# A change to a kernel

A Trainium2 kernel in Tile for eight cores. Each change is traced through the code before it is run; then its result is given, and at the end why.

## The inputs

From the reference program:

~~~python
D_MODEL = 1024
BATCH = 1
SEQ = 1024
DEPTH = 1
D_SSM = 1024
D_ATTN = 1024
D_MIX = D_SSM + D_ATTN
SSM_HEAD_DIM = 64
SSM_HEADS = D_SSM // SSM_HEAD_DIM
SSM_GROUPS = 2
SSM_HPG = SSM_HEADS // SSM_GROUPS
D_STATE = 128
D_CONV = 5
CHUNK = 128
CONV_CH = D_SSM + 2 * SSM_GROUPS * D_STATE
ATTN_HEAD_DIM = 64
ATTN_HEADS = D_ATTN // ATTN_HEAD_DIM
KV_HEADS = 4
Q_PER_KV = ATTN_HEADS // KV_HEADS
WINDOW = 128
BLK = 128
NUM_BUCKETS = 32
MAX_DISTANCE = 128
MAX_EXACT = 8
EPS = 1e-6
NEG_INF = -1e30
PROJ_SIZES = [
    D_SSM,
    CONV_CH,
    2 * SSM_HEADS,
    ATTN_HEADS * ATTN_HEAD_DIM,
    KV_HEADS * ATTN_HEAD_DIM,
    KV_HEADS * ATTN_HEAD_DIM,
    D_ATTN,
]
D_PROJ = int(sum(PROJ_SIZES))
PROJ_SPLITS = [int(s) for s in np.cumsum(PROJ_SIZES)[:-1]]
kernel_name = "hymba_ssd_swa_bidir_layer"
_drawn_inputs = setup_float32
def setup_float32(seed: int = 0) -> dict:
    key = jax.random.key(0)
    ks = jax.random.split(key, 16)
    f32 = jnp.float32
    x = jax.random.normal(ks[0], (BATCH, SEQ, D_MODEL), f32)
    norm_in_g = 1.0 + 0.02 * jax.random.normal(ks[1], (D_MODEL,), f32)
    w_in = jax.random.normal(ks[2], (D_MODEL, D_PROJ), f32) * D_MODEL ** -0.5
    conv_w = jax.random.normal(ks[3], (D_CONV, CONV_CH), f32) * D_CONV ** -0.5
    conv_b = 0.02 * jax.random.normal(ks[4], (CONV_CH,), f32)
    dt0 = jnp.exp(jax.random.uniform(ks[5], (2, SSM_HEADS), f32,
                                     math.log(1e-3), math.log(1e-1)))
    dt_bias = dt0 + jnp.log(-jnp.expm1(-dt0))
    a_log = jnp.log(jax.random.uniform(ks[6], (2, SSM_HEADS), f32, 1.0, 16.0))
    d_skip = 1.0 + 0.1 * jax.random.normal(ks[7], (SSM_HEADS,), f32)
    ssd_norm_g = 1.0 + 0.02 * jax.random.normal(ks[8], (D_SSM,), f32)
    rel_bias = 0.1 * jax.random.normal(ks[9], (NUM_BUCKETS, ATTN_HEADS), f32)
    sink = 0.5 * jax.random.normal(ks[10], (ATTN_HEADS,), f32)
    attn_norm_g = 1.0 + 0.02 * jax.random.normal(ks[11], (D_ATTN,), f32)
    w_out = jax.random.normal(ks[12], (DEPTH, D_MIX, D_MODEL), f32) * D_MIX ** -0.5
    final_norm_g = 1.0 + 0.02 * jax.random.normal(ks[13], (D_MODEL,), f32)
    return {"x": x, "norm_in_g": norm_in_g, "w_in": w_in, "conv_w": conv_w,
            "conv_b": conv_b, "dt_bias": dt_bias, "a_log": a_log, "d_skip": d_skip,
            "ssd_norm_g": ssd_norm_g, "rel_bias": rel_bias, "sink": sink,
            "attn_norm_g": attn_norm_g, "w_out": w_out, "final_norm_g": final_norm_g}
def setup_float32(seed=0):
    import zlib
    import numpy as np
    out = dict(_drawn_inputs(seed))
    spreads = {}
    factors = {'conv_b': 3.514,
     'ssd_norm_g': 6.181,
     'sink': 8.0,
     'attn_norm_g': 5.653,
     'final_norm_g': 2.738}
    for name, (base, spread) in spreads.items():
        noise = np.random.default_rng([zlib.crc32(name.encode()), seed]).standard_normal(out[name].shape)
        drawn = base * np.exp(spread * noise) if base else spread * noise
        out[name] = __import__('jax').numpy.asarray(drawn.astype(out[name].dtype))
    for name, factor in factors.items():
        out[name] = (out[name] * factor).astype(out[name].dtype)
    return out
def setup_inputs():
    return {k: jnp.asarray(v).astype(jnp.bfloat16) for k, v in setup_float32(0).items()}
~~~

## The kernel

This version passes the check below.

~~~python
import math
import numpy as np
import ml_dtypes
from concourse import mybir
import concourse.bass as bass
BF = mybir.dt.bfloat16
F32 = mybir.dt.float32
ACT = mybir.ActivationFunctionType
ALU = mybir.AluOpType
AX = mybir.AxisListType
ET = mybir.EngineType
GROUPS = [list(range(8))]
EPS = 1e-6
_dbg = None
def dump(name, ap):
    if _dbg is not None:
        _dbg(name, ap)
def input_shard_spec():
    return {}
def _consts():
    t = np.arange(128)
    eye = np.eye(128)
    ule = (t[:, None] <= t[None, :]).astype(np.float32)
    uge = (t[:, None] >= t[None, :]).astype(np.float32)
    sgt = (t[:, None] > t[None, :]).astype(np.float32)
    slt = (t[:, None] < t[None, :]).astype(np.float32)
    ones = np.ones((128, 128), np.float32)
    j = np.arange(512)
    rel = j - 255
    half = 16
    n = np.abs(rel)
    nf = np.maximum(n, 1).astype(np.float32)
    large = 8 + (np.log(nf / np.float32(8)) / np.float32(math.log(16.0)) * np.float32(8)).astype(np.int32)
    large = np.minimum(large, half - 1)
    bucket = (rel > 0).astype(np.int32) * half + np.where(n < 8, n, large)
    oh = np.zeros((128, 512), np.float32)
    inw = n <= 128
    oh[bucket[inw], j[inw]] = 1.0
    oh[32, ~inw] = -1e30
    return np.concatenate([eye, ule, uge, sgt, slt, ones, eye[::-1], oh], axis=1).astype(ml_dtypes.bfloat16)
def _edges():
    e = np.zeros((8, 4), np.float32)
    e[0, 0] = -1e30
    e[7, 1] = -1e30
    e[:, 2] = 1.0
    e[:, 3] = 1.0
    e[0, 2] = 0.0
    e[7, 3] = 0.0
    return e
def kernel(tc, ins, outs):
    nc = tc.nc
    out = outs[0]
    V, S, P, T = nc.vector, nc.scalar, nc.gpsimd, nc.tensor
    cst_d = nc.inline_tensor(_consts(), name="cst_tab")
    edge_d = nc.inline_tensor(_edges(), name="edge_tab")
    vd = nc.dram_tensor("vd_scratch", [16, 512], BF)
    x = ins["x"]
    w_in = ins["w_in"]
    w_out = ins["w_out"]
    with tc.sbuf_pool(name="sb", bufs=1) as sb, tc.psum_pool(name="ps", bufs=1) as ps, \
            tc.manual_schedule(engines={ET.PE, ET.DVE, ET.Activation, ET.Pool, ET.SP}):
        SHARE = {"every": "dg", "Wo0": "Wbc", "Wo1": "Wxs0", "Wo2": "Wxs1", "Wo3": "Wkv", "Sf": "af", "Sb": "ab",
                 "yt00": "Xf", "yt01": "Xb", "yt10": "Xfd", "yt11": "Xbd", "snd2": "snd", "yd": "E", "oat": "x0",
                 "ya": "x2", "zs": "gin", "mine": "xn1", "xn0": "xn1", "xn2": "xs", "gas": "xsD", "t32": "yd", "car": "Wbc"}
        def st(shape, dt, name):
            return sb.tile(shape, dt, name=name, tag=SHARE.get(name, name))
        def pa(name, shape=(128, 512), dt=F32):
            return ps.tile(list(shape), dt, name=name, tag="A", bufs=6)
        def pt(name, shape=(128, 1024), dt=BF):
            return ps.tile(list(shape), dt, name=name, tag="T", bufs=2)
        def evac(out_ap, in_ap, eng):
            if eng == "V":
                V.tensor_copy(out=out_ap, in_=in_ap)
            else:
                S.activation(out_ap, in_ap, ACT.Copy)
        def after(inst, dep, why):
            tc.add_manual_dep(inst.ins, dep.ins.name,
                              mybir.DependencyInfo(mybir.DependencyClass.Sync, mybir.DependencyReason.DATA), reason=why)
        chain = []
        def big(eng, **kw):
            d = eng.dma_start(**kw)
            if len(chain) >= 3:
                after(d, chain[-3], "load window")
            chain.append(d)
            return d
        def wload(name, c0, n):
            t = st([128, 8, n], BF, name)
            for hh in range(2):
                big(nc.sync, out=t[:, hh * 4:(hh + 1) * 4, :],
                    in_=w_in[hh * 512:(hh + 1) * 512, c0:c0 + n].rearrange("(k p) c -> p k c", p=128))
            return t
        cst = st([128, 896], BF, "cst")
        oht = st([33, 512], BF, "oht")
        rb = st([33, 16], BF, "rb")
        cwr = st([6, 1536], BF, "cwr")
        cbr = st([1, 1024], BF, "cbr")
        gro = st([1, 1024], BF, "gro")
        gsm = st([16, 128], BF, "gsm")
        small = st([128, 96], BF, "small")
        cst32 = st([128, 4], F32, "cst32")
        P.memset(cst32[:, 0:1], EPS)
        P.memset(cst32[:, 1:2], 1.0)
        P.memset(rb[:], 1.0)
        EPSC = cst32[:, 0:1]
        ONE32 = cst32[:, 1:2]
        S.preload_act_table_set("natural_log_exp_and_others")
        nc.sync.dma_start(out=cst[:], in_=cst_d[:, 0:896])
        nc.sync.dma_start(out=oht[:], in_=cst_d[0:33, 896:1408])
        nc.sync.dma_start(out=rb[0:32, :], in_=ins["rel_bias"][:, :])
        pid = nc.sync.partition_id()
        offs = [((pid + 7) & 7) * 128, pid * 128, ((pid + 1) & 7) * 128]
        nc.scalar.dma_start(out=gro[:], in_=ins["norm_in_g"][:].unsqueeze(0))
        nc.scalar.dma_start(out=cwr[0:5, :], in_=ins["conv_w"][:, :])
        nc.scalar.dma_start(out=cwr[5:6, :], in_=ins["conv_b"][:].unsqueeze(0))
        nc.scalar.dma_start(out=small[:, 32:64], in_=ins["a_log"][:, :].flatten().partition_broadcast(128))
        X = {}
        for b in (1, 0, 2):
            X[b] = st([128, 1024], BF, f"x{b}")
            nc.sync.dma_start(out=X[b][:], in_=x[0, bass.ds(offs[b], 128), :])
            if b == 1:
                nc.sync.dma_start(out=small[:, 0:32], in_=ins["dt_bias"][:, :].flatten().partition_broadcast(128))
        edge = st([128, 4], F32, "edge")
        nc.sync.dma_start(out=edge[:], in_=edge_d[bass.ds(pid, 1), :].squeeze(0).partition_broadcast(128))
        I = cst[:, 0:128]
        ULE = cst[:, 128:256]
        UGE = cst[:, 256:384]
        SGT = cst[:, 384:512]
        SLT = cst[:, 512:640]
        ONES = cst[:, 640:768]
        FLIP = cst[:, 768:896]
        Wbc = wload("Wbc", 2048, 544)
        nc.sync.dma_start(out=cbr[:], in_=ins["conv_b"][0:1024].unsqueeze(0))
        Wxs = [wload("Wxs0", 1024, 512)]
        nc.sync.dma_start(out=small[:, 64:80], in_=ins["d_skip"][:].partition_broadcast(128))
        nc.sync.dma_start(out=small[:, 80:96], in_=ins["sink"][:].partition_broadcast(128))
        nc.sync.dma_start(out=gsm[0:8, :], in_=ins["ssd_norm_g"][:].rearrange("(k p) -> k p", p=128))
        nc.sync.dma_start(out=gsm[8:16, :], in_=ins["attn_norm_g"][:].rearrange("(k p) -> k p", p=128))
        Wxs.append(wload("Wxs1", 1536, 512))
        Wkv = wload("Wkv", 3616, 512)
        biasT = st([128, 16, 388], BF, "biasT")
        kpad = st([128, 4, 384], BF, "kpad")
        P.memset(kpad[:], 0.0)
        negA = st([128, 32], F32, "negA")
        def rstd_of(dst, ss, n):
            S.activation(dst, ss, ACT.Ln, scale=1.0 / n, bias=EPSC)
            S.activation(dst, dst, ACT.Exp, scale=-0.5)
        gin = st([128, 1024], BF, "gin")
        for i in range(2):
            gb = pa("gb")
            T.matmul(gb[:], ONES[0:1, :], gro[:, i * 512:(i + 1) * 512], start=True, stop=True)
            evac(gin[:, i * 512:(i + 1) * 512], gb[:], "SV"[i])
        cps = pa("cps", (128, 72))
        for t in range(12):
            T.matmul(cps[:, t * 6:(t + 1) * 6], cwr[:, t * 128:(t + 1) * 128], cst[0:6, 0:6], start=True, stop=True)
        cw = st([128, 12, 6], F32, "cw")
        V.tensor_copy(out=cw[:].rearrange("p a b -> p (a b)"), in_=cps[:])
        vps = pa("vps", (16, 512))
        T.matmul(vps[:], rb[:], oht[:], start=True, stop=True)
        vsb = st([16, 512], BF, "vsb")
        evac(vsb[:], vps[:], "V")
        nc.scalar.dma_start(out=vd[:, :], in_=vsb[:])
        warm = pa("warm")
        for i in range(7):
            T.matmul(warm[:], I, cst[:, 0:512], start=True, stop=True)
        dg = st([128, 12, 5, 128], BF, "dg")
        def diag(t, eng):
            if eng == "P":
                P.tensor_tensor(out=dg[:, t, :, :], in0=I.unsqueeze(1).to_broadcast([128, 5, 128]),
                                in1=cw[:, t, 0:5].unsqueeze(2).to_broadcast([128, 5, 128]), op=ALU.mult)
                return
            for k in range(5):
                if eng == "V":
                    V.tensor_scalar(out=dg[:, t, k, :], in0=I, scalar1=cw[:, t, k:k + 1], scalar2=None, op0=ALU.mult)
                else:
                    S.activation(dg[:, t, k, :], I, ACT.Copy, scale=cw[:, t, k:k + 1])
        hT = st([128, 8, 384], BF, "hT")
        junk = st([128, 1024], BF, "junk")
        for t in (10, 11, 0, 1, 2, 3):
            diag(t, "P")
        ssq, rsx, xg = {}, {}, {}
        def sq(b):
            ssq[b] = st([128, 1], F32, f"ss{b}")
            rsx[b] = st([128, 1], F32, f"rs{b}")
            S.activation(junk[:], X[b][:], ACT.Square, accum_out=ssq[b][:])
            rstd_of(rsx[b][:], ssq[b][:], 1024.0)
        diag(8, "V")
        def pre(b):
            xg[b] = st([128, 1024], BF, f"xn{b}")
            V.tensor_tensor(out=xg[b][:], in0=X[b][:], in1=gin[:], op=ALU.mult)
        def post(b):
            if b == 1:
                V.tensor_scalar(out=xg[b][:], in0=xg[b][:], scalar1=rsx[b][:], scalar2=None, op0=ALU.mult)
            else:
                V.tensor_scalar(out=xg[b][:], in0=xg[b][:], scalar1=rsx[b][:], scalar2=edge[:, 2 + b // 2:3 + b // 2],
                                op0=ALU.mult, op1=ALU.mult)
            tp = pt(f"tpx{b}")
            for k in range(8):
                T.transpose(tp[:, k * 128:(k + 1) * 128], xg[b][:, k * 128:(k + 1) * 128], I)
            return tp[:].rearrange("p (k s) -> p k s", k=8)
        def hevac(b, tpv):
            evac(hT[:, 0:4, b * 128:(b + 1) * 128], tpv[:, 0:4, :], "V")
            evac(hT[:, 4:8, b * 128:(b + 1) * 128], tpv[:, 4:8, :], "S")
        SHARE["xn0"] = "xs"
        SHARE["xn2"] = "xn1"
        sq(1)
        pre(1)
        t1 = post(1)
        sq(0)
        S.activation(negA[:], small[:, 32:64], ACT.Exp)
        pre(0)
        hevac(1, t1)
        t0 = post(0)
        sq(2)
        hevac(0, t0)
        pre(2)
        t2 = post(2)
        diag(9, "V")
        hevac(2, t2)
        OWN = slice(128, 256)
        HAL = slice(126, 258)
        dps = pa("dps", (128, 32))
        for k in range(8):
            T.matmul(dps[:], hT[:, k, OWN], Wbc[:, k, 512:544], start=(k == 0), stop=(k == 7))
        u = st([128, 32], F32, "u")
        V.tensor_tensor(out=u[:], in0=dps[:], in1=small[:, 0:32], op=ALU.add)
        nu = st([128, 32], F32, "nu")
        V.scalar_tensor_tensor(out=nu[:], in0=u[:], scalar=-1.0, in1=u[:], op0=ALU.mult, op1=ALU.min)
        eu = st([128, 32], F32, "eu")
        S.activation(eu[:], nu[:], ACT.Exp)
        lu = st([128, 32], F32, "lu")
        S.activation(lu[:], eu[:], ACT.Ln, bias=ONE32)
        dt = st([128, 32], F32, "dt")
        V.scalar_tensor_tensor(out=dt[:], in0=u[:], scalar=0.0, in1=lu[:], op0=ALU.max, op1=ALU.add)
        a = st([128, 32], BF, "a")
        V.scalar_tensor_tensor(out=a[:], in0=dt[:], scalar=-1.0, in1=negA[:], op0=ALU.mult, op1=ALU.mult)
        xpre = st([128, 12, 132], BF, "xpre")
        def proj_pre(tiles, wt, c0, eng):
            pp = pa("pp_pre", (128, 3 * 132))
            n = len(tiles)
            for i, t in enumerate(tiles):
                for k in range(8):
                    T.matmul(pp[:, i * 132:(i + 1) * 132], wt[:, k, c0 + i * 128:c0 + (i + 1) * 128], hT[:, k, HAL],
                             start=(k == 0), stop=(k == 7))
            evac(xpre[:, tiles[0]:tiles[0] + n, :].rearrange("p a b -> p (a b)"), pp[:, 0:n * 132], eng)
        bc = st([128, 4, 128], BF, "bc")
        def conv_bc(i):
            pc = pa("pc", (128, 128))
            for k in range(5):
                T.matmul(pc[:], dg[:, 8 + i, k, :], xpre[:, 8 + i, k:k + 128], start=(k == 0), stop=(k == 4))
            S.activation(bc[:, i, :], pc[:], ACT.Silu, bias=cw[:, 8 + i, 5:6])
        xs = st([128, 1024], BF, "xs")
        def conv_xs(hf):
            pc = pa("pcx")
            T.matmul(pc[:], ONES[0:1, :], cbr[:, hf * 512:(hf + 1) * 512], start=True, stop=False)
            for t in range(4):
                for k in range(5):
                    T.matmul(pc[:, t * 128:(t + 1) * 128], xpre[:, hf * 4 + t, k:k + 128], dg[:, hf * 4 + t, k, :],
                             start=False, stop=(k == 4 and t == 3))
            S.activation(xs[:, hf * 512:(hf + 1) * 512], pc[:], ACT.Silu)
        proj_pre([8, 9], Wbc, 0, "V")
        proj_pre([10, 11], Wbc, 256, "V")
        cps2 = pa("cps2", (128, 96))
        T.matmul(cps2[:, 0:16], ULE, a[:, 0:16], start=True, stop=True)
        T.matmul(cps2[:, 16:32], UGE, a[:, 16:32], start=True, stop=True)
        T.matmul(cps2[:, 32:64], ONES, a[:], start=True, stop=True)
        T.matmul(cps2[:, 64:80], SGT, a[:, 0:16], start=True, stop=True)
        T.matmul(cps2[:, 80:96], SLT, a[:, 16:32], start=True, stop=True)
        ecs = st([128, 96], F32, "ecs")
        S.activation(ecs[:], cps2[:], ACT.Exp)
        S.preload_act_table_set("silu_and_others")
        wd = st([128, 32], F32, "wd")
        V.tensor_tensor(out=wd[:], in0=dt[:], in1=ecs[:, 64:96], op=ALU.mult)
        for t in (4, 5, 6, 7):
            diag(t, "V")
        af = st([128, 16, 128], BF, "af")
        ab = st([128, 16, 128], BF, "ab")
        def bc128(o, c, m, q, eng):
            hs = slice(q * 8, (q + 1) * 8)
            eng.tensor_tensor(out=o[:, hs, :], in0=a[:, c + q * 8:c + (q + 1) * 8].unsqueeze(2).to_broadcast([128, 8, 128]),
                              in1=m.unsqueeze(1).to_broadcast([128, 8, 128]), op=ALU.mult)
        for q in range(2):
            bc128(af, 0, ULE, q, P)
            bc128(ab, 16, UGE, q, P)
        snd = st([128, 8, 264], BF, "snd")
        cdv = ecs[:, 32:64].rearrange("p (r d h) -> p d r h", r=2, d=8)
        shi = snd[:, :, 256:260].rearrange("p d (r h) -> p d r h", r=2)
        slo = snd[:, :, 260:264].rearrange("p d (r h) -> p d r h", r=2)
        P.tensor_copy(out=shi, in_=cdv)
        P.tensor_tensor(out=slo, in0=cdv, in1=shi, op=ALU.subtract)
        Wq = [wload(f"Wq{i}", 2592 + 512 * i, 512) for i in range(2)]
        for hh in range(2):
            big(nc.sync, out=biasT[:, hh * 8:(hh + 1) * 8, 0:384], in_=bass.AP(vd, hh * 8 * 512, [[1, 128], [512, 8], [1, 384]]))
        Wga = [wload(f"Wga{i}", 4128 + 512 * i, 512) for i in range(2)]
        Wz = [wload(f"Wz{i}", 512 * i, 512) for i in range(2)]
        for i in range(4):
            conv_bc(i)
        proj_pre([0, 1, 2], Wxs[0], 0, "V")
        proj_pre([3], Wxs[0], 384, "S")
        cbp = pa("cbp", (128, 256))
        for g in range(2):
            T.matmul(cbp[:, g * 128:(g + 1) * 128], bc[:, g, :], bc[:, 2 + g, :], start=True, stop=True)
        tpb = pt("tpb", (128, 256))
        for g in range(2):
            T.transpose(tpb[:, g * 128:(g + 1) * 128], bc[:, g, :], I)
        conv_xs(0)
        Bsn = st([128, 2, 128], BF, "Bsn")
        V.tensor_copy(out=Bsn[:].rearrange("p a b -> p (a b)"), in_=tpb[:])
        cbf = st([128, 2, 128], BF, "cbf")
        cbb = st([128, 2, 128], BF, "cbb")
        cbv = cbp[:].rearrange("p (g l) -> p g l", g=2)
        V.tensor_tensor(out=cbf[:], in0=cbv, in1=ULE.unsqueeze(1).to_broadcast([128, 2, 128]), op=ALU.mult)
        V.tensor_tensor(out=cbb[:], in0=cbv, in1=UGE.unsqueeze(1).to_broadcast([128, 2, 128]), op=ALU.mult)
        xs3 = xs[:].rearrange("p (h d) -> p h d", h=16)
        Xf = st([128, 16, 64], BF, "Xf")
        Xb = st([128, 16, 64], BF, "Xb")
        xsD = st([128, 16, 64], BF, "xsD")
        Xfd = st([128, 16, 64], BF, "Xfd")
        Xbd = st([128, 16, 64], BF, "Xbd")
        def xmul(o, w, c, g, eng):
            hs = slice(g * 8, (g + 1) * 8)
            eng.tensor_tensor(out=o[:, hs, :], in0=xs3[:, hs, :],
                              in1=w[:, c + g * 8:c + (g + 1) * 8].unsqueeze(2).to_broadcast([128, 8, 64]), op=ALU.mult)
        def state(g):
            for di, Xd in ((0, Xfd), (1, Xbd)):
                sp = pa("sp")
                T.matmul(sp[:], Bsn[:, g, :], Xd[:, g * 8:(g + 1) * 8, :].rearrange("p a b -> p (a b)"), start=True, stop=True)
                evac(snd[:, g * 4:(g + 1) * 4, di * 128:(di + 1) * 128], sp[:].rearrange("p (d f) -> p d f", d=4), "VS"[di])
        xmul(Xfd, wd, 0, 0, V)
        xmul(Xbd, wd, 16, 0, V)
        proj_pre([4, 5, 6], Wxs[1], 0, "V")
        proj_pre([7], Wxs[1], 384, "S")
        state(0)
        conv_xs(1)
        S.preload_act_table_set("natural_log_exp_and_others")
        xmul(Xfd, wd, 0, 1, V)
        xmul(Xbd, wd, 16, 1, V)
        for hf in range(2):
            kp = pa("kp", (128, 384))
            for k in range(8):
                T.matmul(kp[:], Wkv[:, k, hf * 128:(hf + 1) * 128], hT[:, k, :], start=(k == 0), stop=(k == 7))
            evac(kpad[0:64, hf * 2, :], kp[0:64, :], "S")
            evac(kpad[64:128, hf * 2 + 1, :], kp[64:128, :], "V")
            if hf == 0:
                state(1)
        E = st([128, 16, 128], BF, "E")
        rcv = st([128, 8, 264], BF, "rcv")
        with tc.collective(replica_groups=GROUPS, shared_outs=[rcv[:]], sems=1) as cc:
            (recv,) = cc.sems
            inc = cc.remote_dma_broadcast_einops(rcv[:], snd[:], remote_sem=recv, rearrange="R p S f -> S p R f")
            xmul(Xf, dt, 0, 0, P)
            xmul(Xb, dt, 16, 0, P)
            xmul(Xf, dt, 0, 1, P)
            cc.wait_inc(recv, inc, acquire=[rcv[:]])
        rdec = st([128, 8, 4], F32, "rdec")
        P.tensor_tensor(out=rdec[:, :, 0:2], in0=rcv[:, :, 256:258], in1=rcv[:, :, 260:262], op=ALU.add)
        P.tensor_tensor(out=rdec[:, ::-1, 2:4], in0=rcv[:, :, 258:260], in1=rcv[:, :, 262:264], op=ALU.add)
        xmul(Xb, dt, 16, 1, P)
        vv = st([128, 3, 256], BF, "vv")
        for b in range(3):
            vp = pa("vp", (128, 256))
            for k in range(8):
                T.matmul(vp[:], hT[:, k, b * 128:(b + 1) * 128], Wkv[:, k, 256:512], start=(k == 0), stop=(k == 7))
            evac(vv[:, b, :], vp[:], "SVS"[b])
        for q in range(4):
            gp = pa("gp")
            T.matmul(gp[:], SGT, af[:, q * 4:(q + 1) * 4, :].rearrange("p a b -> p (a b)"), start=True, stop=False)
            T.matmul(gp[:], SLT, ab[:, q * 4:(q + 1) * 4, :].rearrange("p a b -> p (a b)"), start=False, stop=True)
            S.activation(E[:, q * 4:(q + 1) * 4, :].rearrange("p a b -> p (a b)"), gp[:], ACT.Exp)
        Sf = st([128, 16, 128], BF, "Sf")
        Sb = st([128, 16, 128], BF, "Sb")
        for g in range(2):
            hs = slice(g * 8, (g + 1) * 8)
            V.tensor_tensor(out=Sf[:, hs, :], in0=E[:, hs, :], in1=cbf[:, g, :].unsqueeze(1).to_broadcast([128, 8, 128]), op=ALU.mult)
            V.tensor_tensor(out=Sb[:, hs, :], in0=E[:, hs, :], in1=cbb[:, g, :].unsqueeze(1).to_broadcast([128, 8, 128]), op=ALU.mult)
        snd2 = st([128, 8, 256], BF, "snd2")
        car = st([128, 8, 4, 64], F32, "car")
        P.memset(car[:, 0], 0.0)
        rfl = rcv[:]
        for stp in range(7):
            cf, cb_ = stp, 7 - stp
            inc_ = bass.AP(rfl.tensor, rfl.offset + cf * 264, [list(rfl.ap[0]), [(cb_ - cf) * 264 + 128, 2], [1, 128]])
            nxt = car[:, stp + 1].rearrange("p (r h) d -> p r (h d)", r=2)
            if stp == 0:
                P.tensor_copy(out=nxt, in_=inc_)
                continue
            P.tensor_tensor(out=car[:, stp + 1], in0=car[:, stp], in1=rdec[:, stp, :].unsqueeze(2).to_broadcast([128, 4, 64]), op=ALU.mult)
            P.tensor_tensor(out=nxt, in0=nxt, in1=inc_, op=ALU.add)
        qT = st([128, 8, 128], BF, "qT")
        def qproj(hf):
            qp = pa("qp")
            for j in range(4):
                for k in range(8):
                    T.matmul(qp[:, j * 128:(j + 1) * 128], Wq[hf][:, k, j * 128:(j + 1) * 128], hT[:, k, OWN], start=(k == 0), stop=(k == 7))
            qv = qp[:].rearrange("p (a m s) -> p a m s", a=2, m=2)
            for e in range(2):
                for aa in range(2):
                    o_ = qT[aa * 64:(aa + 1) * 64, hf * 4:(hf + 1) * 4, :].rearrange("p (m e) s -> p e m s", e=2)[:, e]
                    i_ = qv[e * 64:(e + 1) * 64, aa]
                    if e == aa:
                        V.tensor_scalar(out=o_, in0=i_, scalar1=0.125, scalar2=None, op0=ALU.mult)
                    else:
                        S.activation(o_, i_, ACT.Copy, scale=0.125)
        qproj(0)
        qproj(1)
        Wo = []
        for i in range(4):
            t = st([128, 4, 1024], BF, f"Wo{i}")
            r0 = ((i + 2) % 4) * 512
            for hh in range(2):
                big(nc.sync, out=t[:, hh * 2:(hh + 1) * 2, :], in_=w_out[0, r0 + hh * 256:r0 + (hh + 1) * 256, :].rearrange("(k p) c -> p k c", p=128))
            Wo.append(t)
        gfin = st([128, 1024], BF, "gfin")
        nc.sync.dma_start(out=gfin[:], in_=ins["final_norm_g"][:].partition_broadcast(128))
        V.tensor_copy(out=biasT[:, :, 384:385], in_=small[:, 80:96].unsqueeze(2))
        for hh in range(2):
            hs = slice(hh * 8, (hh + 1) * 8)
            V.tensor_scalar(out=biasT[:, hs, 0:128], in0=biasT[:, hs, 0:128], scalar1=edge[:, 0:1], scalar2=None, op0=ALU.add)
            V.tensor_scalar(out=biasT[:, hs, 256:384], in0=biasT[:, hs, 256:384], scalar1=edge[:, 1:2], scalar2=None, op0=ALU.add)
        nm = st([128, 16], F32, "nm")
        den = st([128, 16], F32, "den")
        oat = st([128, 16, 64], BF, "oat")
        heads = [(hf, j, aa) for hf in range(2) for j in range(4) for aa in range(2)]
        SP, PB, PT_, OP = {}, {}, {}, {}
        def hid(i):
            hf, j, aa = heads[i]
            return hf * 8 + aa * 4 + j
        def a_scores(i):
            hf, j, aa = heads[i]
            h = hid(i)
            SP[i] = pa("sps", (128, 388))
            T.matmul(SP[i][:, 0:385], FLIP, biasT[:, h, 0:385], start=True, stop=False)
            T.matmul(SP[i][:, 0:384], qT[:, hf * 4 + j, :], kpad[:, hf * 2 + aa, :], start=False, stop=True)
            V.tensor_reduce(out=nm[:, h:h + 1], in_=SP[i][:, 0:385], axis=AX.X, op=ALU.max, negate=True)
        def a_exp(i):
            h = hid(i)
            PB[i] = sb.tile([128, 388], BF, name="pb", tag="pb", bufs=3)
            S.activation(PB[i][:, 0:385], SP[i][:, 0:385], ACT.Exp, bias=nm[:, h:h + 1], accum_out=den[:, h:h + 1])
        def a_tr(i):
            tpp = pt("tpp", (128, 384))
            for b in range(3):
                T.transpose(tpp[:, b * 128:(b + 1) * 128], PB[i][:, b * 128:(b + 1) * 128], I)
            PT_[i] = sb.tile([128, 384], BF, name="pT", tag="pT", bufs=3)
            evac(PT_[i][:], tpp[:], "VS"[i % 2])
        rd = st([128, 16], F32, "rd")
        def a_pv(i):
            hf, j, aa = heads[i]
            h = hid(i)
            if i % 8 == 0:
                OP[hf] = pa("op_")
            kv = hf * 2 + aa
            for b in range(3):
                T.matmul(OP[hf][:, (h % 8) * 64:(h % 8 + 1) * 64], PT_[i][:, b * 128:(b + 1) * 128], vv[:, b, kv * 64:(kv + 1) * 64],
                         start=(b == 0), stop=(b == 2))
            if i % 8 == 7:
                hs = slice(hf * 8, (hf + 1) * 8)
                V.reciprocal(out=rd[:, hs], in_=den[:, hs])
                V.tensor_tensor(out=oat[:, hs, :], in0=OP[hf][:].rearrange("p (h d) -> p h d", h=8),
                                in1=rd[:, hs].unsqueeze(2).to_broadcast([128, 8, 64]), op=ALU.mult)
        yd = st([128, 1024], F32, "yd")
        def y_diag(g):
            yp = pa("yp")
            T.matmul(yp[:], I, xsD[:, g * 8:(g + 1) * 8, :].rearrange("p a b -> p (a b)"), start=True, stop=False)
            for h in range(8):
                T.matmul(yp[:, h * 64:(h + 1) * 64], Sf[:, g * 8 + h, :], Xf[:, g * 8 + h, :], start=False, stop=False)
                T.matmul(yp[:, h * 64:(h + 1) * 64], Sb[:, g * 8 + h, :], Xb[:, g * 8 + h, :], start=False, stop=(h == 7))
            evac(yd[:, g * 512:(g + 1) * 512], yp[:], "S")
        rcv2 = st([128, 8, 256], BF, "rcv2")
        r2v = rcv2[:].rearrange("p c (d f) -> p c d f", d=2)
        def y_off(g):
            tmp = []
            for di in range(2):
                yo = pa("yo")
                T.matmul(yo[:].rearrange("p (c f) -> p c f", c=4), bc[:, 2 + g, :], r2v[:, g * 4:(g + 1) * 4, di, :], start=True, stop=True)
                tt = st([128, 8, 64], F32, f"yt{g}{di}")
                V.tensor_tensor(out=tt[:], in0=yo[:].rearrange("p (h d) -> p h d", h=8),
                                in1=ecs[:, di * 16 + g * 8:di * 16 + g * 8 + 8].unsqueeze(2).to_broadcast([128, 8, 64]), op=ALU.mult)
                tmp.append(tt[:].rearrange("p a b -> p (a b)"))
            sl = slice(g * 512, (g + 1) * 512)
            P.tensor_tensor(out=tmp[1], in0=tmp[1], in1=yd[:, sl], op=ALU.add)
            P.tensor_tensor(out=yd[:, sl], in0=tmp[0], in1=tmp[1], op=ALU.add)
        gcol = st([128, 16], F32, "gcol")
        zs = st([128, 1024], BF, "zs")
        gas = st([128, 1024], BF, "gas")
        def gate(dst, W, i):
            zp = pa("zp")
            for k in range(8):
                T.matmul(zp[:], hT[:, k, OWN], W[i][:, k, :], start=(k == 0), stop=(k == 7))
            return zp
        def silu(dst, i, zp):
            S.activation(dst[:, i * 512:(i + 1) * 512], zp[:], ACT.Silu)
        def a2a2():
            S.activation(snd2[:, :, 0:128].rearrange("p c (h d) -> p c h d", h=2), car[:, :, 0:2, :], ACT.Copy)
            S.activation(snd2[:, ::-1, 128:256].rearrange("p c (h d) -> p c h d", h=2), car[:, :, 2:4, :], ACT.Copy)
            with tc.collective(replica_groups=GROUPS, shared_outs=[rcv2[:]], sems=1) as cc:
                (recv,) = cc.sems
                inc = cc.remote_dma_broadcast_einops(rcv2[:], snd2[:], remote_sem=recv, rearrange="R p S f -> S p R f")
                xmul(xsD, small, 64, 0, P)
                xmul(xsD, small, 64, 1, P)
                cc.wait_inc(recv, inc, acquire=[rcv2[:]])
        for i in range(19):
            if i == 4:
                a2a2()
            if i < 16:
                a_scores(i)
            if 1 <= i < 17:
                a_exp(i - 1)
            if 2 <= i < 18:
                a_tr(i - 2)
            if i >= 3:
                a_pv(i - 3)
            if i == 9:
                y_diag(0)
            if i == 11:
                y_diag(1)
            if i == 14:
                y_off(0)
            if i == 16:
                y_off(1)
        S.preload_act_table_set("silu_and_others")
        T_g = [gate(gas, Wga, 0), gate(gas, Wga, 1)]
        silu(gas, 0, T_g[0])
        silu(gas, 1, T_g[1])
        ya = st([128, 1024], BF, "ya")
        V.tensor_tensor(out=ya[:], in0=oat[:].rearrange("p a b -> p (a b)"), in1=gas[:], op=ALU.mult)
        gps = pa("gps", (128, 16))
        T.matmul(gps[:], gsm[:], cst[0:16, 0:16], start=True, stop=True)
        V.tensor_copy(out=gcol[:], in_=gps[:])
        T_z = [gate(zs, Wz, 0), gate(zs, Wz, 1)]
        silu(zs, 0, T_z[0])
        silu(zs, 1, T_z[1])
        S.preload_act_table_set("natural_log_exp_and_others")
        ssa = st([128, 1], F32, "ssa")
        S.activation(junk[:], ya[:], ACT.Square, accum_out=ssa[:])
        ys = st([128, 1024], BF, "ys")
        sss = st([128, 2], F32, "sss")
        for g in range(2):
            sl = slice(g * 512, (g + 1) * 512)
            V.tensor_tensor(out=ys[:, sl], in0=yd[:, sl], in1=zs[:, sl], op=ALU.mult)
            S.activation(junk[:, sl], ys[:, sl], ACT.Square, accum_out=sss[:, g:g + 1])
        ra = st([128, 1], F32, "ra")
        rstd_of(ra[:], ssa[:], 1024.0)
        rs_ = st([128, 2], F32, "rs_")
        rstd_of(rs_[:], sss[:], 512.0)
        V.tensor_scalar(out=ya[:], in0=ya[:], scalar1=ra[:], scalar2=None, op0=ALU.mult)
        for g in range(2):
            sl = slice(g * 512, (g + 1) * 512)
            V.tensor_scalar(out=ys[:, sl], in0=ys[:, sl], scalar1=rs_[:, g:g + 1], scalar2=None, op0=ALU.mult)
        oacc = [pa(f"oacc{i}") for i in range(2)]
        for i in range(2):
            T.matmul(oacc[i][:], I, X[1][:, i * 512:(i + 1) * 512], start=True, stop=False)
        yT = {}
        for which, y in ((1, ya), (0, ys)):
            tp = pt("tpy")
            for k in range(8):
                T.transpose(tp[:, k * 128:(k + 1) * 128], y[:, k * 128:(k + 1) * 128], I)
            yT[which] = st([128, 8, 128], BF, f"yT{which}")
            for hh in range(2):
                ks = slice(hh * 4, (hh + 1) * 4)
                V.tensor_tensor(out=yT[which][:, ks, :], in0=tp[:].rearrange("p (k s) -> p k s", k=8)[:, ks, :],
                                in1=gcol[:, which * 8 + hh * 4:which * 8 + hh * 4 + 4].unsqueeze(2).to_broadcast([128, 4, 128]), op=ALU.mult)
        for j in range(8):
            which = 1 if j < 4 else 0
            for i in range(2):
                for kk in (2 * j, 2 * j + 1):
                    T.matmul(oacc[i][:], yT[which][:, kk % 8, :], Wo[kk // 4][:, kk % 4, i * 512:(i + 1) * 512],
                             start=False, stop=(kk == 15))
        fs = st([128, 2], F32, "fs")
        fr = st([128, 1], F32, "fr")
        t32 = st([128, 1024], F32, "t32")
        mine = st([128, 1024], BF, "mine")
        for i in range(2):
            sl = slice(i * 512, (i + 1) * 512)
            S.activation(junk[:, sl], oacc[i][:], ACT.Square, accum_out=fs[:, i:i + 1])
            V.tensor_tensor(out=t32[:, sl], in0=oacc[i][:], in1=gfin[:, sl], op=ALU.mult)
        V.tensor_tensor(out=fr[:], in0=fs[:, 0:1], in1=fs[:, 1:2], op=ALU.add)
        rstd_of(fr[:], fr[:], 1024.0)
        V.tensor_scalar(out=mine[:, 0:512], in0=t32[:, 0:512], scalar1=fr[:], scalar2=None, op0=ALU.mult)
        S.activation(mine[:, 512:1024], t32[:, 512:1024], ACT.Copy, scale=fr[:])
        every = st([128, 8, 1024], BF, "every")
        with tc.collective(replica_groups=GROUPS, shared_outs=[every[:]], sems=1) as cc:
            (recv,) = cc.sems
            inc = cc.remote_dma_broadcast_einops(every[:], mine[:], remote_sem=recv, repeat="R p f -> S p R f")
            cc.wait_inc(recv, inc, acquire=[every[:]])
        nc.sync.dma_start(out=out[0].rearrange("(r p) f -> p r f", p=128), in_=every[:])
~~~

## The check

Each version is built for the chip and then run in the instruction-level simulator with its race detector on. The run must end, and the outputs must be finite and agree with the reference within bounds. A version can fail by a data race, a semaphore race, a deadlock, NaN or inf, wrong values, a read of memory that it has not written, or a refusal by the build. The simulator fills memory that was never written with NaN and refuses most reads of bytes that still belong to an earlier tile. Tile gives a tile its slot at its first write; tiles of one tag take their slots in the order in which the code first writes them, while other ready work may be reordered; a deadlock over slots is found when the kernel is built. The race detector takes semaphore waits and drains, with what follows from them, as order. Queue order serves between TensorE's matmuls and transposes, except in the row-tile case below; on another engine it does not order a compute instruction's write after an earlier compute instruction's read, whatever the distance. It also counts as data races, when nothing orders them, two engines on one PSUM bank and 32-partition quadrant, reads included; two matmuls from different row tiles of one tiling mode into one bank and quadrant; and two Pool instructions in which different Q7 cores both read or both write the same 16 partitions, the cores being counted from each operand's start partition. A wait on an engine's compute instruction covers its earlier compute instructions. Most reads of SBUF or PSUM bytes last written under another tensor's name are refused, padding included.

## Change 1, to the kernel above

~~~diff
--- before.py
+++ after.py
@@ -59,9 +59,9 @@
     w_out = ins["w_out"]
     with tc.sbuf_pool(name="sb", bufs=1) as sb, tc.psum_pool(name="ps", bufs=1) as ps, \
             tc.manual_schedule(engines={ET.PE, ET.DVE, ET.Activation, ET.Pool, ET.SP}):
-        SHARE = {"every": "dg", "Wo0": "Wbc", "Wo1": "Wxs0", "Wo2": "Wxs1", "Wo3": "Wkv", "Sf": "af", "Sb": "ab",
+        SHARE = {"every": "dg", "Wo0": "Wbc", "Wo1": "Wxs0", "Wo2": "Wxs1", "Wo3": "Wga0", "Sf": "af", "Sb": "ab",
                  "yt00": "Xf", "yt01": "Xb", "yt10": "Xfd", "yt11": "Xbd", "snd2": "snd", "yd": "E", "oat": "x0",
-                 "ya": "x2", "zs": "gin", "mine": "xn1", "xn0": "xn1", "xn2": "xs", "gas": "xsD", "t32": "yd", "car": "Wbc"}
+                 "zs": "gin", "mine": "xn1", "xn0": "xn1", "xn2": "xs", "gas": "x2", "t32": "yd", "car": "Wz0"}
         def st(shape, dt, name):
             return sb.tile(shape, dt, name=name, tag=SHARE.get(name, name))
         def pa(name, shape=(128, 512), dt=F32):
@@ -136,7 +136,6 @@
         nc.sync.dma_start(out=gsm[0:8, :], in_=ins["ssd_norm_g"][:].rearrange("(k p) -> k p", p=128))
         nc.sync.dma_start(out=gsm[8:16, :], in_=ins["attn_norm_g"][:].rearrange("(k p) -> k p", p=128))
         Wxs.append(wload("Wxs1", 1536, 512))
-        Wkv = wload("Wkv", 3616, 512)
         biasT = st([128, 16, 388], BF, "biasT")
         kpad = st([128, 4, 384], BF, "kpad")
         P.memset(kpad[:], 0.0)
@@ -287,11 +286,12 @@
         slo = snd[:, :, 260:264].rearrange("p d (r h) -> p d r h", r=2)
         P.tensor_copy(out=shi, in_=cdv)
         P.tensor_tensor(out=slo, in0=cdv, in1=shi, op=ALU.subtract)
+        Wz = [wload(f"Wz{i}", 512 * i, 512) for i in range(2)]
+        Wga = [wload(f"Wga{i}", 4128 + 512 * i, 512) for i in range(2)]
+        Wkv = wload("Wkv", 3616, 512)
         Wq = [wload(f"Wq{i}", 2592 + 512 * i, 512) for i in range(2)]
         for hh in range(2):
             big(nc.sync, out=biasT[:, hh * 8:(hh + 1) * 8, 0:384], in_=bass.AP(vd, hh * 8 * 512, [[1, 128], [512, 8], [1, 384]]))
-        Wga = [wload(f"Wga{i}", 4128 + 512 * i, 512) for i in range(2)]
-        Wz = [wload(f"Wz{i}", 512 * i, 512) for i in range(2)]
         for i in range(4):
             conv_bc(i)
         proj_pre([0, 1, 2], Wxs[0], 0, "V")
@@ -331,30 +331,46 @@
         proj_pre([7], Wxs[1], 384, "S")
         state(0)
         conv_xs(1)
-        S.preload_act_table_set("natural_log_exp_and_others")
+        zs = st([128, 1024], BF, "zs")
+        gas = st([128, 1024], BF, "gas")
+        def gate(dst, W, i):
+            zp = pa("zp")
+            for k in range(8):
+                T.matmul(zp[:], hT[:, k, OWN], W[i][:, k, :], start=(k == 0), stop=(k == 7))
+            S.activation(dst[:, i * 512:(i + 1) * 512], zp[:], ACT.Silu)
         xmul(Xfd, wd, 0, 1, V)
         xmul(Xbd, wd, 16, 1, V)
+        xmul(Xf, dt, 0, 0, P)
+        xmul(Xb, dt, 16, 0, P)
+        xmul(xsD, small, 64, 0, P)
+        gate(zs, Wz, 0)
+        state(1)
+        E = st([128, 16, 128], BF, "E")
+        rcv = st([128, 8, 264], BF, "rcv")
+        with tc.collective(replica_groups=GROUPS, shared_outs=[rcv[:]], sems=1) as cc:
+            (recv,) = cc.sems
+            inc = cc.remote_dma_broadcast_einops(rcv[:], snd[:], remote_sem=recv, rearrange="R p S f -> S p R f")
+            xmul(Xf, dt, 0, 1, P)
+            xmul(Xb, dt, 16, 1, P)
+            xmul(xsD, small, 64, 1, P)
+            cc.wait_inc(recv, inc, acquire=[rcv[:]])
+        rdec = st([128, 8, 4], F32, "rdec")
+        P.tensor_tensor(out=rdec[:, :, 0:2], in0=rcv[:, :, 256:258], in1=rcv[:, :, 260:262], op=ALU.add)
+        P.tensor_tensor(out=rdec[:, ::-1, 2:4], in0=rcv[:, :, 258:260], in1=rcv[:, :, 262:264], op=ALU.add)
+        gate(zs, Wz, 1)
+        gate(gas, Wga, 0)
+        gate(gas, Wga, 1)
+        S.preload_act_table_set("natural_log_exp_and_others")
+        gps = pa("gps", (128, 16))
+        T.matmul(gps[:], gsm[:], cst[0:16, 0:16], start=True, stop=True)
+        gcol = st([128, 16], F32, "gcol")
+        V.tensor_copy(out=gcol[:], in_=gps[:])
         for hf in range(2):
             kp = pa("kp", (128, 384))
             for k in range(8):
                 T.matmul(kp[:], Wkv[:, k, hf * 128:(hf + 1) * 128], hT[:, k, :], start=(k == 0), stop=(k == 7))
             evac(kpad[0:64, hf * 2, :], kp[0:64, :], "S")
             evac(kpad[64:128, hf * 2 + 1, :], kp[64:128, :], "V")
-            if hf == 0:
-                state(1)
-        E = st([128, 16, 128], BF, "E")
-        rcv = st([128, 8, 264], BF, "rcv")
-        with tc.collective(replica_groups=GROUPS, shared_outs=[rcv[:]], sems=1) as cc:
-            (recv,) = cc.sems
-            inc = cc.remote_dma_broadcast_einops(rcv[:], snd[:], remote_sem=recv, rearrange="R p S f -> S p R f")
-            xmul(Xf, dt, 0, 0, P)
-            xmul(Xb, dt, 16, 0, P)
-            xmul(Xf, dt, 0, 1, P)
-            cc.wait_inc(recv, inc, acquire=[rcv[:]])
-        rdec = st([128, 8, 4], F32, "rdec")
-        P.tensor_tensor(out=rdec[:, :, 0:2], in0=rcv[:, :, 256:258], in1=rcv[:, :, 260:262], op=ALU.add)
-        P.tensor_tensor(out=rdec[:, ::-1, 2:4], in0=rcv[:, :, 258:260], in1=rcv[:, :, 262:264], op=ALU.add)
-        xmul(Xb, dt, 16, 1, P)
         vv = st([128, 3, 256], BF, "vv")
         for b in range(3):
             vp = pa("vp", (128, 256))
@@ -405,7 +421,7 @@
         Wo = []
         for i in range(4):
             t = st([128, 4, 1024], BF, f"Wo{i}")
-            r0 = ((i + 2) % 4) * 512
+            r0 = i * 512
             for hh in range(2):
                 big(nc.sync, out=t[:, hh * 2:(hh + 1) * 2, :], in_=w_out[0, r0 + hh * 256:r0 + (hh + 1) * 256, :].rearrange("(k p) c -> p k c", p=128))
             Wo.append(t)
@@ -433,13 +449,13 @@
             V.tensor_reduce(out=nm[:, h:h + 1], in_=SP[i][:, 0:385], axis=AX.X, op=ALU.max, negate=True)
         def a_exp(i):
             h = hid(i)
-            PB[i] = sb.tile([128, 388], BF, name="pb", tag="pb", bufs=3)
+            PB[i] = sb.tile([128, 388], BF, name="pb", tag="pb", bufs=4)
             S.activation(PB[i][:, 0:385], SP[i][:, 0:385], ACT.Exp, bias=nm[:, h:h + 1], accum_out=den[:, h:h + 1])
         def a_tr(i):
             tpp = pt("tpp", (128, 384))
             for b in range(3):
                 T.transpose(tpp[:, b * 128:(b + 1) * 128], PB[i][:, b * 128:(b + 1) * 128], I)
-            PT_[i] = sb.tile([128, 384], BF, name="pT", tag="pT", bufs=3)
+            PT_[i] = sb.tile([128, 384], BF, name="pT", tag="pT", bufs=4)
             evac(PT_[i][:], tpp[:], "VS"[i % 2])
         rd = st([128, 16], F32, "rd")
         def a_pv(i):
@@ -478,78 +494,24 @@
             sl = slice(g * 512, (g + 1) * 512)
             P.tensor_tensor(out=tmp[1], in0=tmp[1], in1=yd[:, sl], op=ALU.add)
             P.tensor_tensor(out=yd[:, sl], in0=tmp[0], in1=tmp[1], op=ALU.add)
-        gcol = st([128, 16], F32, "gcol")
-        zs = st([128, 1024], BF, "zs")
-        gas = st([128, 1024], BF, "gas")
-        def gate(dst, W, i):
-            zp = pa("zp")
-            for k in range(8):
-                T.matmul(zp[:], hT[:, k, OWN], W[i][:, k, :], start=(k == 0), stop=(k == 7))
-            return zp
-        def silu(dst, i, zp):
-            S.activation(dst[:, i * 512:(i + 1) * 512], zp[:], ACT.Silu)
-        def a2a2():
-            S.activation(snd2[:, :, 0:128].rearrange("p c (h d) -> p c h d", h=2), car[:, :, 0:2, :], ACT.Copy)
-            S.activation(snd2[:, ::-1, 128:256].rearrange("p c (h d) -> p c h d", h=2), car[:, :, 2:4, :], ACT.Copy)
-            with tc.collective(replica_groups=GROUPS, shared_outs=[rcv2[:]], sems=1) as cc:
-                (recv,) = cc.sems
-                inc = cc.remote_dma_broadcast_einops(rcv2[:], snd2[:], remote_sem=recv, rearrange="R p S f -> S p R f")
-                xmul(xsD, small, 64, 0, P)
-                xmul(xsD, small, 64, 1, P)
-                cc.wait_inc(recv, inc, acquire=[rcv2[:]])
-        for i in range(19):
-            if i == 4:
-                a2a2()
-            if i < 16:
-                a_scores(i)
-            if 1 <= i < 17:
-                a_exp(i - 1)
-            if 2 <= i < 18:
-                a_tr(i - 2)
-            if i >= 3:
-                a_pv(i - 3)
-            if i == 9:
-                y_diag(0)
-            if i == 11:
-                y_diag(1)
-            if i == 14:
-                y_off(0)
-            if i == 16:
-                y_off(1)
-        S.preload_act_table_set("silu_and_others")
-        T_g = [gate(gas, Wga, 0), gate(gas, Wga, 1)]
-        silu(gas, 0, T_g[0])
-        silu(gas, 1, T_g[1])
-        ya = st([128, 1024], BF, "ya")
-        V.tensor_tensor(out=ya[:], in0=oat[:].rearrange("p a b -> p (a b)"), in1=gas[:], op=ALU.mult)
-        gps = pa("gps", (128, 16))
-        T.matmul(gps[:], gsm[:], cst[0:16, 0:16], start=True, stop=True)
-        V.tensor_copy(out=gcol[:], in_=gps[:])
-        T_z = [gate(zs, Wz, 0), gate(zs, Wz, 1)]
-        silu(zs, 0, T_z[0])
-        silu(zs, 1, T_z[1])
-        S.preload_act_table_set("natural_log_exp_and_others")
-        ssa = st([128, 1], F32, "ssa")
-        S.activation(junk[:], ya[:], ACT.Square, accum_out=ssa[:])
+        ssa = st([128, 2], F32, "ssa")
+        ya = oat[:].rearrange("p a b -> p (a b)")
+        def a_gate(hf):
+            sl = slice(hf * 512, (hf + 1) * 512)
+            V.tensor_tensor(out=ya[:, sl], in0=ya[:, sl], in1=gas[:, sl], op=ALU.mult)
+            S.activation(junk[:, sl], ya[:, sl], ACT.Square, accum_out=ssa[:, hf:hf + 1])
         ys = st([128, 1024], BF, "ys")
         sss = st([128, 2], F32, "sss")
-        for g in range(2):
+        rs_ = st([128, 2], F32, "rs_")
+        def y_gate(g):
             sl = slice(g * 512, (g + 1) * 512)
             V.tensor_tensor(out=ys[:, sl], in0=yd[:, sl], in1=zs[:, sl], op=ALU.mult)
             S.activation(junk[:, sl], ys[:, sl], ACT.Square, accum_out=sss[:, g:g + 1])
-        ra = st([128, 1], F32, "ra")
-        rstd_of(ra[:], ssa[:], 1024.0)
-        rs_ = st([128, 2], F32, "rs_")
-        rstd_of(rs_[:], sss[:], 512.0)
-        V.tensor_scalar(out=ya[:], in0=ya[:], scalar1=ra[:], scalar2=None, op0=ALU.mult)
-        for g in range(2):
-            sl = slice(g * 512, (g + 1) * 512)
+            rstd_of(rs_[:, g:g + 1], sss[:, g:g + 1], 512.0)
             V.tensor_scalar(out=ys[:, sl], in0=ys[:, sl], scalar1=rs_[:, g:g + 1], scalar2=None, op0=ALU.mult)
-        oacc = [pa(f"oacc{i}") for i in range(2)]
-        for i in range(2):
-            T.matmul(oacc[i][:], I, X[1][:, i * 512:(i + 1) * 512], start=True, stop=False)
         yT = {}
-        for which, y in ((1, ya), (0, ys)):
+        oacc = []
+        def o_tr(which, y):
             tp = pt("tpy")
             for k in range(8):
                 T.transpose(tp[:, k * 128:(k + 1) * 128], y[:, k * 128:(k + 1) * 128], I)
@@ -558,12 +520,59 @@
                 ks = slice(hh * 4, (hh + 1) * 4)
                 V.tensor_tensor(out=yT[which][:, ks, :], in0=tp[:].rearrange("p (k s) -> p k s", k=8)[:, ks, :],
                                 in1=gcol[:, which * 8 + hh * 4:which * 8 + hh * 4 + 4].unsqueeze(2).to_broadcast([128, 4, 128]), op=ALU.mult)
-        for j in range(8):
-            which = 1 if j < 4 else 0
+        def o_x():
+            oacc.extend([pa("oacc0"), pa("oacc1")])
             for i in range(2):
-                for kk in (2 * j, 2 * j + 1):
-                    T.matmul(oacc[i][:], yT[which][:, kk % 8, :], Wo[kk // 4][:, kk % 4, i * 512:(i + 1) * 512],
-                             start=False, stop=(kk == 15))
+                T.matmul(oacc[i][:], I, X[1][:, i * 512:(i + 1) * 512], start=True, stop=False)
+        def o_mm(js):
+            for j in js:
+                which = 0 if j < 4 else 1
+                for i in range(2):
+                    for kk in (2 * j, 2 * j + 1):
+                        T.matmul(oacc[i][:], yT[which][:, kk % 8, :], Wo[kk // 4][:, kk % 4, i * 512:(i + 1) * 512],
+                                 start=False, stop=(kk == 15))
+        def a2a2():
+            S.activation(snd2[:, :, 0:128].rearrange("p c (h d) -> p c h d", h=2), car[:, :, 0:2, :], ACT.Copy)
+            S.activation(snd2[:, ::-1, 128:256].rearrange("p c (h d) -> p c h d", h=2), car[:, :, 2:4, :], ACT.Copy)
+            with tc.collective(replica_groups=GROUPS, shared_outs=[rcv2[:]], sems=1) as cc:
+                (recv,) = cc.sems
+                inc = cc.remote_dma_broadcast_einops(rcv2[:], snd2[:], remote_sem=recv, rearrange="R p S f -> S p R f")
+                cc.wait_inc(recv, inc, acquire=[rcv2[:]])
+        L1, L2, L3 = 1, 3, 5
+        for i in range(16 + L3):
+            if i == 3:
+                a2a2()
+            if i < 16:
+                a_scores(i)
+            if L1 <= i < 16 + L1:
+                a_exp(i - L1)
+            if L2 <= i < 16 + L2:
+                a_tr(i - L2)
+            if i >= L3:
+                a_pv(i - L3)
+                if (i - L3) % 8 == 7:
+                    a_gate((i - L3) // 8)
+            if i == 1:
+                y_diag(0)
+            if i == 2:
+                y_diag(1)
+            if i == 7:
+                y_off(0)
+            if i == 9:
+                y_off(1)
+            if i == 11:
+                y_gate(0)
+            if i == 13:
+                y_gate(1)
+        o_tr(0, ys)
+        o_x()
+        o_mm(range(0, 4))
+        ra = st([128, 1], F32, "ra")
+        V.tensor_tensor(out=ra[:], in0=ssa[:, 0:1], in1=ssa[:, 1:2], op=ALU.add)
+        rstd_of(ra[:], ra[:], 1024.0)
+        V.tensor_scalar(out=ya, in0=ya, scalar1=ra[:], scalar2=None, op0=ALU.mult)
+        o_tr(1, ya)
+        o_mm(range(4, 8))
         fs = st([128, 2], F32, "fs")
         fr = st([128, 1], F32, "fr")
         t32 = st([128, 1024], F32, "t32")
~~~

### Trace

1. The diff, hunk by hunk.
 - SHARE: Wo3 moves to tag Wga0, `gas` to x2 and `car` to Wz0. `ya` loses its tile.
 - `Wkv` load moves later. The load order becomes Wz, Wga, Wkv, Wq, biasT.
 - Gates for `zs` and `gas` move ahead of attention, with Silu inside `gate`. All `Xf`, `Xb`, `xsD` products move to before or inside collective 1. `gps`/`gcol` move earlier, and `state(1)` leaves the kp loop.
 - `r0 = i * 512` for Wo.
 - pb and pT get 4 buffers.
 - `ya` becomes a view of `oat`, `ssa` becomes [128,2], and `a_gate`, `y_gate`, `o_tr`, `o_x`, `o_mm` are added.
 - The loop runs 21 trips with lags 1, 3, 5, and `a2a2` at i=3 has no xmuls in its body.

2. Does `car` in Wz0 destroy weights still needed? Wz0 is 8*512*2 = 8192 B, and `car` is 8*4*64*4 = 8192 B. The only reader is `gate(zs, Wz, 0)`, traced before `P.memset(car[:, 0], 0.0)`. The memset waits for those PE reads through the slot release. PE needs nothing from `car` to get there, so no cycle forms. Wz1 shares with nobody.

3. Wo3 in Wga0: 4*1024*2 = 8192 B, equal sizes. `gate(gas, Wga, 0)` precedes the Wo loads in the code. SP stalls at Wo3 until PE has done that gate. The gate needs Wga0 (loaded earlier on SP), hT and a bank. Wo0 now follows Wbc directly, whose readers are `dps` and `proj_pre`. These close.

4. `gas` in x2: X[2] is read by `sq(2)` and `pre(2)`, both long before the first Silu into `gas`. `zs` in gin: `pre(2)` is gin's last reader, also earlier. `oat` in x0: X[0] is finished. X[1] has its own tag and is still intact for `o_x`.

5. Does SBUF still fit? Only pb (776 padded to 800) and pT (768) grow, but the total is near the limit, so it is added in bytes with 32 B padding.
 - cst through cst32: 10496. Three x: 6144. edge: 32. Sum 16672.
 - Wbc 8704, Wxs 16384, Wkv 8192: 49952.
 - biasT 12416, kpad 3072, negA 128, gin 2048, cw 288, vsb 1024: 68928.
 - dg/every 16384, hT 6144, junk 2048, ss/rs 192, xn1 2048, xs 2048: 97792.
 - u to dt 640, a 64, xpre 3168, bc 1024, ecs 384, wd 128: 103200.
 - af, ab 8192, snd 4224, Wq, Wga, Wz 49152: 164768.
 - Bsn, cbf, cbb 1536, four X products 8192, xsD 2048, E 4096, rcv 4224, rdec 128: 184992.
 - vv 1536, qT 2048, gfin 2048, nm/den/rd 192: 190816.
 - pb 3200, pT 3072, rcv2 4096, gcol 64, four small 128, ys 2048, yT 4096, fs/fr 64, t32 4096: 211680.
 By the Trainium skill's SBUF page the usable size is about 208 KiB. The margin is about 1,200 B, so it fits, narrowly.

6. Score pipeline. At i=0 only `a_scores(0)` runs. At i=1, `a_exp(0)`. At i=3, `a_tr(0)`. At i=5, `a_pv(0)`. At i=12, `a_pv(7)` then `a_gate(0)`. At i=18, `a_tr(15)`. At i=20, `a_pv(15)` then `a_gate(1)`. In trip i, `a_exp(i-1)` precedes `a_tr(i-3)`, so three pb are live. Likewise pT i-3, i-4, i-5 are live. Four buffers cover both.

7. Can the six A banks deadlock? At i=7 the live tiles are sps6, sps7, OP[0] and two `yo`: five. At i=12 the first sps and OP[0] are held, with OP[1] starting at i=13. If slots rotated strictly, OP[0] would block a later sps; in the passing loop six sps tiles (4 to 9) follow OP[0], which ends at i=10, so a strict rotation would already block there. Slots therefore come from a free pool. Every release depends on work traced earlier. T has two banks and each `tpp` is evacuated in its own trip.

8. `y_diag(0)` at i=1 reads `xsD`, `Xf`, `Xb`, `Sf`, `Sb`. Pool wrote both halves of `xsD`, `Xf` and `Xb` before or inside collective 1, after `conv_xs(1)`. Vector wrote `Sf` and `Sb` before the loop. `yd` takes E's slot after those Vector reads. `yt00` and `yt01` take Xf and Xb at i=7, after both `y_diag` calls (i=1, 2). `yt10` and `yt11` take Xfd and Xbd, last read by `state(1)`.

9. Collective 1: `snd` is complete, since `state(0)`, `state(1)` and shi/slo all precede it. `state(1)` reads Xfd/Xbd group 1, written by the two `xmul` calls just above. PE runs `gate(zs, Wz, 0)` first, which waits only for a load that depends on no collective.

10. `a2a2` at i=3: Scalar waits for Pool's `car` chain, which waits for collective 1; Pool then sends. Does the lost body of xmuls take an ordering with it? Their output `xsD` is now written earlier, and `cc.wait_inc(recv, inc, acquire=[rcv2[:]])` still stands before `y_off(0)` at i=7. snd2 reuses snd under the same slot release.

11. `y_gate(0)` at i=11 reads `yd` half 0 after `y_off(0)`; `y_gate(1)` at 13 follows `y_off(1)` at 9. `rs_[:, g]` comes from `sss[:, g]` with n=512, as before. `a_gate(hf)` covers columns hf*512 onwards, exactly heads hf*8 to hf*8+7, whose `den` is complete. `ssa` columns are added and divided by 1024: the same mean.

12. Output indices: j=0..3 gives kk=0..7, Wo[0] and Wo[1] (rows 0 to 1023, the SSM rows), with yT[0] and gcol 0:8 from ssd_norm_g. j=4..7 gives kk=8..15, Wo[2] and Wo[3], with yT[1] and gcol 8:16. The changed `r0` and the swapped `which` agree. kk=15 stops.

13. Accumulation bits: `o_x` opens each oacc bank with start=True on all 512 columns, and no other start falls in those banks before kk=15. `o_tr` goes to T banks. The PSUM page's warning about a second first_mm in one bank is not triggered; OP groups in one bank run one after another.

14. Activation sets: all Silu calls precede the preload back to natural_log_exp; Exp, Ln, Square and Copy follow. Names: `gate` uses OWN and hT, both defined earlier; `silu` and `T_g` have no remaining use. `gcol` is written before `o_tr`. Operands are legal: Pool touches SBUF only, and PSUM inputs stay one per Vector instruction.

15. Weighing: no fault was found. The riskiest new access is `car` over Wz0, closed by `gate(zs, Wz, 0)` standing before the memset. The thin space margin of about 1,200 B is the remaining doubt. The forecast is a pass.

Verdict before the run: it passes the check (chance of passing: 85 in 100).

### Result

The version passed the check.

## Why change 1 passed

A near version read memory that it had not written, or went out of bounds:

~~~text
concourse.bass_interp.WorkerFailure: Worker process crashed during simulation: 1 (exit code 1), 2 (exit code 1), 3 (exit code 1), 4 (exit code 1), 5 (exit code 1), 6 (exit code 1), 7 (exit code 1), 8 (exit code 1)
Worker 1 raised RuntimeError: Attempt to read data for sbuf tensor xsD_487 (id: 66) accessed memory that's uninitialized
(The other workers' errors are in this exception's `raised`, and on stderr.)
~~~

From that version to this one:

~~~diff
--- before.py
+++ after.py
@@ -341,4 +341,7 @@
         xmul(Xfd, wd, 0, 1, V)
         xmul(Xbd, wd, 16, 1, V)
+        xmul(Xf, dt, 0, 0, P)
+        xmul(Xb, dt, 16, 0, P)
+        xmul(xsD, small, 64, 0, P)
         gate(zs, Wz, 0)
         state(1)
@@ -348,12 +351,11 @@
             (recv,) = cc.sems
             inc = cc.remote_dma_broadcast_einops(rcv[:], snd[:], remote_sem=recv, rearrange="R p S f -> S p R f")
-            xmul(Xf, dt, 0, 0, P)
-            xmul(Xb, dt, 16, 0, P)
             xmul(Xf, dt, 0, 1, P)
+            xmul(Xb, dt, 16, 1, P)
+            xmul(xsD, small, 64, 1, P)
             cc.wait_inc(recv, inc, acquire=[rcv[:]])
         rdec = st([128, 8, 4], F32, "rdec")
         P.tensor_tensor(out=rdec[:, :, 0:2], in0=rcv[:, :, 256:258], in1=rcv[:, :, 260:262], op=ALU.add)
         P.tensor_tensor(out=rdec[:, ::-1, 2:4], in0=rcv[:, :, 258:260], in1=rcv[:, :, 262:264], op=ALU.add)
-        xmul(Xb, dt, 16, 1, P)
         gate(zs, Wz, 1)
         gate(gas, Wga, 0)
@@ -536,6 +538,4 @@
                 (recv,) = cc.sems
                 inc = cc.remote_dma_broadcast_einops(rcv2[:], snd2[:], remote_sem=recv, rearrange="R p S f -> S p R f")
-                xmul(xsD, small, 64, 0, P)
-                xmul(xsD, small, 64, 1, P)
                 cc.wait_inc(recv, inc, acquire=[rcv2[:]])
         L1, L2, L3 = 1, 3, 5
~~~

The near version and the passing one both call `y_diag(0)` and `y_diag(1)` in trips 1 and 2 of the attention loop; the diff between them leaves those lines alone. Each opens with `T.matmul(yp[:], I, xsD[:, g * 8:(g + 1) * 8, :]...)`, so both halves of `xsD` must be written earlier in the code. Two lines do that: `xmul(xsD, small, 64, 0, P)` before `state(1)`, and `xmul(xsD, small, 64, 1, P)` inside the first collective.

The near version kept both products inside `a2a2()`. That function is called when `i == 3`, after both `y_diag` calls. The first matmul of `y_diag(0)` therefore had no earlier write to depend on, and the read preceded its producer in the traced code. The message names exactly this tile: "sbuf tensor xsD_487" accessed memory "that's uninitialized". It names no instruction, but `y_diag` holds the only read of `xsD`, and `y_diag(0)` is its first call.

In the kernel before the change the same two products also stood in `a2a2()`. They were safe there because `a2a2()` ran at `i == 4` and `y_diag(0)` at `i == 9`. The deciding rule is in the check's text and the message: most reads of unwritten bytes are refused, and this matmul's was. Dependencies follow the order in which the code writes and reads.

The other moved buffers hold too. `car` takes Wz0 only after the matmuls of `gate(zs, Wz, 0)`, and the SBUF sum recounts to 211680 B against about 212,800 B.

On a chip. No chip run of this version is shown, and a pass in the simulator leaves that open.

The trace in hindsight. The forecast was right. Step 8 decided it: it placed both halves of `xsD` before the `y_diag` calls at i=1 and i=2, which is where the near version broke.

Step 7 is false in "six sps tiles (4 to 9) follow OP[0], which ends at i=10". `a_scores(10)` runs before `a_pv(7)` in trip 10, so seven follow, 4 to 10. Its point survives, since a strict rotation over six slots would already block at tile 9. Its free-pool conclusion was inferred from the passing loop, not from a printed rule. The same step is also false in "At i=12 the first sps and OP[0] are held": the first sps is last read by `a_exp(0)` in trip 1, and what trip 12 holds beside OP[0] is sps 11 and sps 12, which is still within six banks.

Step 5's bytes recount correctly, including `t32` apart from `yd`, and the build settles the margin of about 1,200 B. The result also settles the doubts over bank slots and over `car` in Wz0.

To carry over. When a consumer is moved earlier in a software-pipelined loop, list every operand it reads and find the trip or block in which each one is written, including writes placed as filler inside a collective or a helper function. Check that each half of such a tile is written before the first call that reads it.
